# A change to a kernel

A Trainium2 kernel in Tile for eight cores. Each change is traced through the code before it is run; then its result is given, and at the end why.

## The inputs

From the reference program:

~~~python
D_MODEL = 1024
BATCH = 1
SEQ = 1024
DEPTH = 2
GRID_W = 64
CTX_LEN = 256
HEAD_DIM = 64
N_Q_HEADS = 8
N_KV_HEADS = 2
Q_PER_KV = N_Q_HEADS // N_KV_HEADS
ATTN_WIDTH = N_Q_HEADS * HEAD_DIM
KV_WIDTH = N_KV_HEADS * HEAD_DIM
N_FOURIER_GROUPS = 8
FOURIER_GROUP_DIM = 64
FOURIER_WIDTH = N_FOURIER_GROUPS * FOURIER_GROUP_DIM
MIX_WIDTH = ATTN_WIDTH + FOURIER_WIDTH
IN_WIDTH = ATTN_WIDTH + 2 * KV_WIDTH + FOURIER_WIDTH
WINDOW = 128
BLOCK = 128
FFN_HIDDEN = -(-8 * D_MODEL // (3 * 256)) * 256
ROPE_THETA = 10000.0
ROPE_PAIRS_PER_AXIS = HEAD_DIM // 4
RMS_EPS = 1e-6
N_MOD = 6
NEG_INF = -1e30
kernel_name = 'hybrid_fourier_windowed_gqa_dit_block'
_drawn_inputs = setup_float32
def setup_float32(seed: int = 0) -> dict:
    key = jax.random.key(0)
    ks = jax.random.split(key, 17)
    f32 = jnp.float32
    D = D_MODEL
    def nrm(k, shape, s):
        return jax.random.normal(k, shape, f32) * s
    return {
        'x': nrm(ks[0], (BATCH, SEQ, D), 1.0),
        'c': nrm(ks[1], (BATCH, D), 1.0),
        'ctx': nrm(ks[2], (BATCH, CTX_LEN, D), 1.0),
        'c_ctx': nrm(ks[3], (D,), 1.0),
        'w_ada': nrm(ks[4], (DEPTH, D, N_MOD * D), 0.5 * D ** -0.5),
        'b_ada': nrm(ks[5], (DEPTH, N_MOD * D), 0.02),
        'norm_pre_mix': 1.0 + nrm(ks[6], (DEPTH, D), 0.05),
        'norm_post_mix': 1.0 + nrm(ks[7], (DEPTH, D), 0.05),
        'norm_pre_ffn': 1.0 + nrm(ks[8], (DEPTH, D), 0.05),
        'norm_post_ffn': 1.0 + nrm(ks[9], (DEPTH, D), 0.05),
        'w_in': nrm(ks[10], (DEPTH, D, IN_WIDTH), D ** -0.5),
        'w_out': nrm(ks[11], (DEPTH, MIX_WIDTH, D), MIX_WIDTH ** -0.5),
        'w_fourier': nrm(ks[12], (DEPTH, N_FOURIER_GROUPS, FOURIER_GROUP_DIM, FOURIER_GROUP_DIM), FOURIER_GROUP_DIM ** -0.5),
        'sink': nrm(ks[13], (DEPTH, N_Q_HEADS), 0.5),
        'w_gate': nrm(ks[14], (DEPTH, D, FFN_HIDDEN), D ** -0.5),
        'w_up': nrm(ks[15], (DEPTH, D, FFN_HIDDEN), D ** -0.5),
        'w_down': nrm(ks[16], (DEPTH, FFN_HIDDEN, D), FFN_HIDDEN ** -0.5),
    }
def setup_float32(seed=0):
    import zlib
    import numpy as np
    out = dict(_drawn_inputs(seed))
    spreads = {}
    factors = {'norm_pre_mix': 2.73, 'norm_post_mix': 2.752, 'norm_post_ffn': 2.807, 'sink': 64.0}
    for name, (base, spread) in spreads.items():
        noise = np.random.default_rng([zlib.crc32(name.encode()), seed]).standard_normal(out[name].shape)
        drawn = base * np.exp(spread * noise) if base else spread * noise
        out[name] = __import__('jax').numpy.asarray(drawn.astype(out[name].dtype))
    for name, factor in factors.items():
        out[name] = (out[name] * factor).astype(out[name].dtype)
    return out
def setup_inputs():
    return {k: jnp.asarray(v).astype(jnp.bfloat16) for k, v in setup_float32(0).items()}
~~~

## The kernel

This version passes the check below. Parts that the changes do not touch are left out, as marked.

~~~python
import numpy as np
import ml_dtypes
import concourse.bass as bass
from concourse import mybir
BF = mybir.dt.bfloat16
F32 = mybir.dt.float32
I32 = mybir.dt.int32
AF = mybir.ActivationFunctionType
OP = mybir.AluOpType
AX = mybir.AxisListType
G8 = [list(range(8))]
D, S, C = 1024, 1024, 256
NX, NC = 128, 32
T0 = NX + NC
HID = 2816
NH = HID // 128
EPS = 1e-6
MS = {mybir.EngineType.PE, mybir.EngineType.Activation, mybir.EngineType.DVE}
CT = slice(NX - NC, NX)
ALL = ("core_a", "core_b", "hbm")
O_COS, O_SIN, O_MASK, O_ID, O_SW, O_C64, O_CSC, O_CS = 0, 128, 256, 512, 640, 768, 1024, 1152
NCONST = O_CS + 2048
def input_shard_spec():
    return {
        "x": (None, ALL, None),
        "ctx": (None, ALL, None),
        "w_ada": (None, ALL, None),
        "c": (None, ALL),
        "c_ctx": (ALL,),
    }
def build_consts():
# ... lines 32 to 45 left out
        sl = slice(64 * g, 64 * g + 64)
        c64[sl, 0, sl] = np.cos(ang64) / 8
        c64[sl, 1, sl] = -np.sin(ang64) / 8
    for r in range(8):
# ... lines 50 to 56 left out
        mp = np.where(q[None, :] >= q[:, None], 0.0, -1e30)
# ... lines 58 to 67 left out
        for a in range(2):
            n = a * 128 + p
            k = r * 32 + np.arange(32)
            ang = 2 * np.pi * ((n[:, None] * k[None, :]) % 256) / 256
            out[r, :, O_CSC + a * 64:O_CSC + a * 64 + 32] = np.cos(ang) / 16
            out[r, :, O_CSC + a * 64 + 32:O_CSC + a * 64 + 64] = np.sin(ang) / 16
        for b in range(8):
            n = b * 128 + p
            ang = 2 * np.pi * ((n[:, None] * t[None, :]) % 1024) / 1024
            o = O_CS + b * 256
            out[r, :, o:o + 128] = np.cos(ang) / 32
            out[r, :, o + 128:o + 256] = np.sin(ang) / 32
    return out.astype(bf)
def kernel(tc, ins, outs):
    nc = tc.nc
    out = outs[0]
    V, A, P, PE, SP = nc.vector, nc.scalar, nc.gpsimd, nc.tensor, nc.sync
    cd = nc.inline_tensor(build_consts(), name="core_consts")
    with (
        tc.sbuf_pool(name="cst", bufs=1) as cst,
        tc.sbuf_pool(name="wts", bufs=1) as wts,
        tc.sbuf_pool(name="chk", bufs=18) as chk,
        tc.sbuf_pool(name="act", bufs=1) as act,
        tc.sbuf_pool(name="tmp", bufs=3) as tmp,
        tc.psum_pool(name="pm", bufs=4) as pm,
        tc.psum_pool(name="pb", bufs=2) as pb,
    ):
        pid_s = SP.partition_id()
        pid_v = V.partition_id()
        start = tc.manual_schedule(engines=MS)
        start.__enter__()
        cc_ = act.tile([128, 2], BF, name="cc")
        A.dma_start(out=cc_[:, 0:1], in_=ins["c"].rearrange("o p -> p o"))
        A.dma_start(out=cc_[:, 1:2], in_=ins["c_ctx"].rearrange("(p o) -> p o", o=1))
        xr = act.tile([128, 1024], BF, name="xr")
        cr = act.tile([128, 1024], BF, name="cr")[CT]
        rows = act.tile([64, 128], BF, name="rows")
        browsx = act.tile([96, 128], BF, name="brows")
        def load_norm(i, nm):
            A.dma_start(out=rows[16 * i:16 * i + 16, :], in_=ins[nm].rearrange("l (k p) -> (l k) p", p=128))
        A.dma_start(out=browsx[:], in_=ins["b_ada"].rearrange("l (k p) -> (l k) p", p=128))
        load_norm(0, "norm_pre_mix")
        sink = act.tile([128, 16], BF, name="sink")
        P.memset(sink[:], 0.0)
        K = cst.tile([128, O_CS], BF, name="K")
        CS = cst.tile([128, 8, 256], BF, name="CS")
        wf = [cst.tile([128, 4, 128], BF, name=f"wf{l}") for l in range(2)]
        ident = K[:, O_ID:O_ID + 128]
        wdma, hold = [], []
        def wload(eng, o, i):
            ins_ = eng.dma_start(out=o, in_=i)
            wdma.append(ins_)
            if hold:
                tc.add_manual_dep(
                    ins_.ins, hold[-1].ins.name,
                    mybir.DependencyInfo(mybir.DependencyClass.Sync, mybir.DependencyReason.DATA),
                    reason="the exchange goes first")
            if len(wdma) > 3:
                tc.add_manual_dep(
                    ins_.ins, wdma[-4].ins.name,
                    mybir.DependencyInfo(mybir.DependencyClass.Sync, mybir.DependencyReason.DATA),
                    reason="bound the weight loads in flight")
            return ins_
        def load_ada(l, j):
            t = chk.tile([128, 2048], BF, name="chunk")
            wload(SP, t[:], ins["w_ada"][l, :, 2048 * j:2048 * j + 2048])
            return t
        def load_win(l):
            t = wts.tile([128, 8, 1280], BF, name="win")
            for c0, c1 in ((512, 1280), (0, 512)):
                for h in range(2):
                    wload(SP, t[:, 4 * h:4 * h + 4, c0:c1],
                          ins["w_in"][l, h * 512:(h + 1) * 512, c0:c1].rearrange("(k p) n -> p k n", p=128))
            return t
        def load_wout(l):
            t = wts.tile([128, 8, 1024], BF, name="wout")
            w = ins["w_out"][l]
            for g in range(2):
                wload(SP, t[64 * g:64 * g + 64, 0:4, :],
                      w[256 * g:256 * g + 256, :].rearrange("(j p) n -> p j n", p=64))
            for h in range(2):
                wload(SP, t[:, 4 + 2 * h:6 + 2 * h, :],
                      w[512 + 256 * h:768 + 256 * h, :].rearrange("(k p) n -> p k n", p=128))
            return t
        def load_gu(l, js):
            gu = []
            for j in js:
                pair = []
                for nm in ("w_gate", "w_up"):
                    t = chk.tile([128, 2048], BF, name="chunk")
                    tv = t[:].rearrange("p (k n) -> p k n", k=8)
                    wload(SP, tv, ins[nm][l, :, j * 256:(j + 1) * 256].rearrange("(k p) n -> p k n", p=128))
                    pair.append(tv)
                gu.append(pair)
            return gu
        def load_dn(l):
            dn = []
            for q in range(4):
                part = []
                for k0, kn in ((0, 8), (8, 8), (16, 6)):
                    t = chk.tile([128, 2048], BF, name="chunk")
                    tv = t[:].rearrange("p (k n) -> p k n", k=8)
                    wload(SP, tv[:, 0:kn, :], ins["w_down"][l, k0 * 128:(k0 + kn) * 128, q * 256:(q + 1) * 256]
                          .rearrange("(k p) n -> p k n", p=128))
                    part.append(tv)
                dn.append(part)
            return dn
        adaA = load_ada(0, 0)
        SP.dma_start(out=K[:], in_=cd[bass.ds(pid_s, 1), :, 0:O_CS].rearrange("o p f -> (o p) f"))
        SP.dma_start(out=xr[:], in_=ins["x"][0])
        SP.dma_start(out=cr, in_=ins["ctx"][0])
        win = load_win(0)
        SP.dma_start(out=CS[:], in_=cd[bass.ds(pid_s, 1), :, O_CS:].rearrange("o p (b f) -> (o p) b f", b=8))
        ones = cst.tile([128, 128], BF, name="ones")
        P.memset(ones[:], 1.0)
        onerow = cst.tile([128, 128], BF, name="onerow")
        P.memset(onerow[:], 0.0)
        P.memset(onerow[0:1, :], 1.0)
        qz = cst.tile([128, 8, NX], BF, name="qz")
        P.memset(qz[:], 0.0)
        qzc = cst.tile([128, 2, 4, NC], BF, name="qzc")
        P.memset(qzc[:], 0.0)
        zeros = cst.tile([128, 128], BF, name="zeros")
# ... lines 191 to 193 left out
        sc = cst.tile([128, 2], BF, name="sc")
# ... lines 195 to 197 left out
        def nrm(i, l):
            return vecs[:, 16 * i + 8 * l:8 + 16 * i + 8 * l]
        def fill(n):
            t = pm.tile([128, 512], F32, name="mm")
            for _ in range(n):
                PE.matmul(t[:], zeros[:], K[:, 0:512], start=True, stop=True)
        modA = act.tile([128, 16, 2], F32, name="modA")
        evA = act.tile([128, 8, 32], F32, name="evA")
        modB = act.tile([128, 80, 2], F32, name="modB")
        evB = act.tile([128, 8, 160], F32, name="evB")
        mod = cst.tile([128, 96, 2], F32, name="mod")
        def bias(i0, n):
            return vecb[:, i0:i0 + n].unsqueeze(2).broadcast_to([128, n, 2])
        def allgather(dst, src, pat):
            with tc.collective(replica_groups=G8, shared_outs=[dst], sems=1) as cc:
                (recv,) = cc.sems
                inc = cc.remote_dma_broadcast_einops(dst, src, remote_sem=recv, repeat=pat)
                cc.wait_inc(recv, inc, acquire=[dst])
        def mod_add(i0, n, ev):
            m = mod[:, i0:i0 + n, :]
            V.tensor_reduce(out=m.rearrange("p a b -> p (a b)"), in_=ev.rearrange("p r f -> p f r"), axis=AX.X, op=OP.add)
            V.tensor_tensor(out=m, in0=m, in1=bias(i0, n), op=OP.add)
        def mod_prep(l, parts=(0, 1)):
            m = mod[:, 48 * l:48 * l + 48, :]
            r = {"sh1": m[:, 0:8, :], "sh2": m[:, 24:32, :]}
            for nm, isc, ini in ((("gsc1", 8, 0),) if 0 in parts else ()) + ((("gsc2", 32, 2),) if 1 in parts else ()):
                t = cst.tile([128, 8, 2], F32, name=f"{nm}_{l}")
                V.tensor_scalar(out=t[:], in0=m[:, isc:isc + 8, :], scalar1=1.0, scalar2=None, op0=OP.add)
                V.tensor_tensor(out=t[:], in0=t[:], in1=nrm(ini, l).unsqueeze(2).broadcast_to([128, 8, 2]), op=OP.mult)
                r[nm] = t
            if 1 not in parts:
                return r
            for nm, ig, ini in (("gg1", 16, 1), ("gg2", 40, 3)):
                t = cst.tile([128, 8, 2], F32, name=f"{nm}_{l}")
                V.tensor_tensor(out=t[:], in0=m[:, ig:ig + 8, :], in1=nrm(ini, l).unsqueeze(2).broadcast_to([128, 8, 2]), op=OP.mult)
                q = cst.tile([128, 8, 2, 2], BF, name=f"{nm}q_{l}")
                P.memset(q[:], 1.0)
                V.tensor_tensor(out=q[:, :, :, 1], in0=t[:], in1=t[:], op=OP.mult)
                r[nm] = (t, q)
            return r
        def mod_a():
            psA = pm.tile([128, 16, 2], F32, name="mm")
            for i in range(16):
                PE.matmul(psA[:, i, :], adaA[:, 128 * i:128 * i + 128], sc[:], start=True, stop=True)
            V.tensor_copy(out=modA[:], in_=psA[:])
            allgather(evA[:], modA[:].rearrange("p a b -> p (a b)"), "R p f -> S p R f")
        mod_a()
        X = act.tile([128, 8, T0], F32, name="X")
        for h in range(2):
            pt = pm.tile([128, 4, T0], BF, name="mm")
            for k in range(4):
                kk = 4 * h + k
                PE.transpose(pt[:, k, 0:NX], xr[:, kk * 128:(kk + 1) * 128], ident)
                PE.transpose(pt[:, k, NX:T0], cr[:, kk * 128:(kk + 1) * 128], K[CT, O_ID + NX - NC:O_ID + NX])
            V.tensor_copy(out=X[:, 4 * h:4 * h + 4, :], in_=pt[:])
        vecs = cst.tile([128, 64], F32, name="vecs")
        vecb = cst.tile([128, 96], F32, name="vecb")
        pv = pm.tile([128, 256], BF, name="mm")
        PE.transpose(pv[:, 0:96], browsx[:], ident[0:96, 0:96])
        PE.transpose(pv[:, 128:192], rows[:], ident[0:64, 0:64])
        V.tensor_copy(out=vecb[:], in_=pv[:, 0:96])
        V.tensor_copy(out=vecs[:], in_=pv[:, 128:192])
        identf = cst.tile([128, 128], F32, name="identf")
        V.tensor_copy(out=identf[:], in_=ident)
        onesf = cst.tile([128, 128], F32, name="onesf")
        P.memset(onesf[:], 1.0)
        def colzero(ps, n, first=True):
            PE.matmul(ps[:, 0:n], zeros[:], ones[:, 0:n], start=first, stop=not first)
        def colsum(ps, j, t, rx, rc):
            w = rx.shape[-1]
            PE.matmul(ps[:, j:j + w], t[:, 0:NX], rx, start=False, stop=False)
            if rc is not None:
                PE.matmul(ps[:, 3 + j:3 + j + w], t[:, NC:T0], rc, start=False, stop=False)
        epsc = cst.tile([128, 1], F32, name="epsc")
        P.memset(epsc[:], EPS)
        one = cst.tile([1, 1], F32, name="one")
        P.memset(one[:], 1.0)
        def act_table(func, after):
            junk = tmp.tile([1, 1], F32, name="junk")
            A.activation(junk[:], after, func, scale=0.0, bias=one[:])
        def rsqrt(dst, src, scale):
            s_ = tmp.tile([128, 2], F32, name="rq_s")
            w = src.shape[-1]
            A.activation(s_[:, 0:w], src, AF.Sqrt, scale=scale, bias=epsc[:])
            V.reciprocal(out=dst, in_=s_[:, 0:w])
            return s_
        def bcast(ps, r, ctx):
            dg = tmp.tile([128, T0], F32, name="dg")
            V.tensor_scalar(out=dg[:, 0:NX], in0=identf[:], scalar1=r[:, 0:1], scalar2=None, op0=OP.mult)
            if ctx:
                V.tensor_scalar(out=dg[:, NX:T0], in0=identf[:, CT], scalar1=r[:, 1:2], scalar2=None, op0=OP.mult)
            t = T0 if ctx else NX
            PE.matmul(ps[:, 0:t], onesf[:], dg[:, 0:t], start=True, stop=True)
            return ps
        def norm_k(h, k, rb, t, g, s):
            tn = tmp.tile([128, T0], F32, name="tn")
            V.tensor_tensor(out=tn[:, 0:t], in0=X[:, k, 0:t], in1=rb[:, 0:t], op=OP.mult)
            A.activation(h[:, k, 0:NX], tn[:, 0:NX], AF.Identity, bias=s[:, k, 0:1], scale=g[:, k, 0:1])
            if t > NX:
                P.tensor_scalar(out=h[:, k, NX:T0], in0=tn[:, NX:T0], scalar1=g[:, k, 1:2], scalar2=s[:, k, 1:2],
                                op0=OP.mult, op1=OP.add)
        def norm_mod(rb, t, g, s):
            h = act.tile([128, 8, T0], BF, name="h")
            for k in range(8):
                norm_k(h, k, rb, t, g, s)
            return h
        sxx = act.tile([128, 2], F32, name="sxx")
        P.memset(sxx[:], 1.0)
        sqj = act.tile([128, 8, T0], BF, name="yg")[:].rearrange("p a b -> p (a b)")[:, 0:1024]
        A.activation(sqj, xr[:], AF.Square, scale=1.0 / 32, accum_out=sxx[:, 0:1])
        A.activation(sqj[CT, :], cr, AF.Square, scale=1.0 / 32, accum_out=sxx[CT, 1:2])
        r0 = tmp.tile([128, 2], F32, name="rcol")
        s0 = rsqrt(r0[:], sxx[:], 1.0)
        act_table(AF.Exp, s0[0:1, 0:1])
        rb0 = pb.tile([128, 2, 512], F32, name="big")
        bcast(rb0[:, 0], r0, True)
        mod_add(0, 16, evA[:])
        mp = mod_prep(0, (0,))
        h = norm_mod(rb0[:, 0], T0, mp["gsc1"], mp["sh1"])
        A.dma_start(out=sink[0:1, :], in_=ins["sink"].rearrange("l h -> (l h)").unsqueeze(0))
        for l in range(2):
            for g in range(2):
                A.dma_start(out=wf[l][64 * g:64 * g + 64, :, 64 * g:64 * g + 64],
                            in_=ins["w_fourier"][l].rearrange("(q g) c d -> g c q d", g=2)[g])
        FA = [cst.tile([128, 4, 256], BF, name=f"FA{l}") for l in range(2)]
        def fourier_channel(l):
            for s in range(2):
                ps = pm.tile([128, 4, 128], F32, name="mm")
                PE.matmul(ps[:], K[:, O_C64 + 128 * s:O_C64 + 128 * s + 128], wf[l][:], start=True, stop=True)
                (A.copy if s else V.tensor_copy)(out=FA[l][:, :, 128 * s:128 * s + 128], in_=ps[:])
        start.__exit__(None, None, None)
        def resid(l, t, ytiles, gg, nxt, table):
            ctx = t == T0
            gt, gq = gg
            yg = act.tile([128, 8, T0], BF, name="yg")
            st = pm.tile([128, 6], F32, name="mm")
            colzero(st, 6)
            pend = []
            def sums():
                o, sq, xy = pend.pop(0)
                colsum(st, 0, sq, gq[:, o, 0, :], gq[:, o, 1, :] if ctx else None)
                colsum(st, 2, xy, ones[:, 0:1], ones[:, 0:1] if ctx else None)
            for o in range(8):
# ... lines 341 to 343 left out
                sq = tmp.tile([128, T0], BF, name="sq")
# ... lines 345 to 348 left out
                xy = tmp.tile([128, T0], BF, name="xy")
# ... lines 350 to 355 left out
            m = tmp.tile([128, 2, 3], F32, name="mcol")
            r1 = tmp.tile([128, 2], F32, name="rcol")
            s1 = tmp.tile([128, 2], F32, name="rq_s")
            A.activation(s1[:], st[:, 0:6:3], AF.Sqrt, scale=1.0 / D, bias=epsc[:])
            rbt = pb.tile([128, 2, 512], F32, name="big")
            r1b, r2b = rbt[:, 0], rbt[:, 1]
            stv = st[:].rearrange("p (a b) -> p a b", a=2)
            V.tensor_scalar(out=m[:, :, 1], in0=stv[:, :, 1], scalar1=1.0 / D, scalar2=None, op0=OP.mult)
            V.tensor_scalar(out=m[:, :, 2], in0=stv[:, :, 2], scalar1=2.0 / D, scalar2=None, op0=OP.mult)
            V.reciprocal(out=r1[:], in_=s1[:])
            a = tmp.tile([128, 2], F32, name="acol")
            r2 = tmp.tile([128, 2], F32, name="rcol")
            for c in range(2 if ctx else 1):
                V.scalar_tensor_tensor(out=a[:, c:c + 1], in0=m[:, c, 1:2], scalar=r1[:, c:c + 1], in1=m[:, c, 2:3], op0=OP.mult, op1=OP.add)
                V.scalar_tensor_tensor(out=sxx[:, c:c + 1], in0=a[:, c:c + 1], scalar=r1[:, c:c + 1], in1=sxx[:, c:c + 1], op0=OP.mult, op1=OP.add)
            fill(5)
            bcast(r1b, r1, ctx)
            cw = 2 if ctx else 1
            s2 = rsqrt(r2[:, 0:cw], sxx[:, 0:cw], 1.0)
            act_table(table, s2[0:1, 0:1])
            fill(2)
            bcast(r2b, r2, ctx)
            fill(12)
            g, sh = nxt
            h = act.tile([128, 8, T0], BF, name="h")
            def upd(k, eng):
                yr = tmp.tile([128, T0], F32, name="tn")
                V.tensor_tensor(out=yr[:, 0:t], in0=yg[:, k, 0:t], in1=r1b[:, 0:t], op=OP.mult)
                eng.tensor_tensor(out=X[:, k, 0:t], in0=yr[:, 0:t], in1=X[:, k, 0:t], op=OP.add)
            upd(0, V)
            norm_k(h, 0, r2b, t, g, sh)
            for k in (1, 3, 5):
                upd(k, P)
                upd(k + 1, V)
                norm_k(h, k, r2b, t, g, sh)
                norm_k(h, k + 1, r2b, t, g, sh)
            upd(7, V)
            norm_k(h, 7, r2b, t, g, sh)
            return h
        def layer(l, win, wout, gu, dn, mp, h):
            ctxq = l == 0
            t = T0 if ctxq else NX
            wl = win
            pay1 = act.tile([128, 320], BF, name="pay1")
            pay2 = act.tile([128, 640], BF, name="pay2")
            ev1 = act.tile([128, 10, 320], BF, name="ev1")
            ev2 = act.tile([128, 8, 640], BF, name="ev2")
            nu = 640 if ctxq else 512
            P.memset(ev1[:, 0, 0:256], 0.0)
            P.memset(ev1[:, 9, 0:256], 0.0)
            if True:
                with tc.collective(replica_groups=G8, shared_outs=[ev1[:, 1:9, :], ev2[:, :, 0:nu]], sems=2) as cc:
                    pk = pm.tile([128, T0], F32, name="mm")
                    pvv = pm.tile([128, 128], F32, name="mm")
                    pvc = pm.tile([128, NC], F32, name="mm")
                    pu = pm.tile([128, 512], F32, name="mm")
# ... lines 412 to 418 left out
                    ksb = tmp.tile([128, NX], BF, name="ksb")
                    A.copy(out=ksb[:], in_=pk[:, 0:NX])
                    V.tensor_copy(out=pay1[:, 256:288], in_=pk[:, NX:T0])
                    psw = pm.tile([128, NX], F32, name="mm")
                    PE.matmul(psw[:], K[:, O_SW:O_SW + 128], ksb[:], start=True, stop=True)
                    A.copy(out=pay1[:, 128:256], in_=pvv[:])
                    V.tensor_copy(out=pay1[:, 288:320], in_=pvc[:])
                    t1 = tmp.tile([128, NX], BF, name="kt1")
                    V.tensor_tensor(out=t1[:], in0=ksb[:], in1=K[:, O_COS:O_COS + 128], op=OP.mult)
                    t2 = tmp.tile([128, NX], BF, name="kt2")
                    V.tensor_tensor(out=t2[:], in0=psw[:], in1=K[:, O_SIN:O_SIN + 128], op=OP.mult)
                    V.tensor_tensor(out=pay1[:, 0:128], in0=t1[:], in1=t2[:], op=OP.add)
                    inc1 = cc.remote_dma_broadcast_einops(ev1[:, 1:9, :], pay1[:], remote_sem=cc.sems[0], repeat="R p f -> S p R f")
                    PE.matmul(pu[:], h[:, 7, 0:NX], wl[:, 7, 768:1280], start=False, stop=True)
                    A.copy(out=pay2[:, 0:512], in_=pu[:])
                    if ctxq:
                        pc = pm.tile([128, 4, NC], F32, name="mm")
# ... lines 436 to 443 left out
                if l == 0:
                    adaB = [load_ada(0, 1), load_ada(0, 2)] + [load_ada(1, j) for j in range(3)]
                    wout = load_wout(0)
                    gu = load_gu(0, range(NH // 2))
# ... lines 448 to 450 left out
                pq = pb.tile([128, 4, 256], F32, name="big")
# ... lines 452 to 454 left out
                qsb = act.tile([128, 4, T0], BF, name="qsb")
# ... lines 456 to 469 left out
                pqs = pm.tile([128, 4, NX], F32, name="mm")
                PE.matmul(pqs[:], K[:, O_SW:O_SW + 128], qsb[:, :, 0:NX], start=True, stop=True)
                qt = act.tile([128, 4, NX], BF, name="qt")
                q1 = act.tile([128, 4, NX], BF, name="q1")
# ... lines 474 to 484 left out
                mixT = act.tile([128, 8, T0], BF, name="mixT")
                nb = act.tile([128, 2, 256], BF, name="nb")
                V.tensor_copy(out=nb[:, 0:1, :], in_=ev1[:, bass.ds(pid_v, 1), 0:256])
                V.tensor_copy(out=nb[:, 1:2, :], in_=ev1[:, bass.ds(pid_v + 2, 1), 0:256])
                vcT = act.tile([128, 2, 128], BF, name="vcT")
                V.tensor_copy(out=vcT[:].rearrange("p a (r c) -> p (a r) c", r=4), in_=ev1[:, 1:9, 288:320])
                vc = act.tile([128, 2, 128], BF, name="vc")
                vblk = [nb[:, 0, 128:256], nb[:, 1, 128:256], vc[:, 0, :], vc[:, 1, :], pay1[:, 128:256]]
                PT = act.tile([128, 5120], BF, name="hid")[:].rearrange("p (b h q) -> p b h q", b=5, h=8)
                ngm = act.tile([128, 8], F32, name="ngm")
                rsm = act.tile([128, 8], F32, name="rsm")
                Ps, ps_ = {}, {}
                def scores(hd):
                    ps = ps_[hd] = pb.tile([128, 1024], F32, name="big")
                    q_ = qz[:, hd, :]
                    PE.matmul(ps[:, 0:256], q_, nb[:, :, 0:128], start=True, stop=False)
                    PE.matmul(ps[:, 0:256], ident, K[:, O_MASK:O_MASK + 256], start=False, stop=True)
                    PE.matmul(ps[:, 256:512], q_, ev1[:, 1:9, 256:288], start=True, stop=True)
                    PE.matmul(ps[:, 512:640], q_, pay1[:, 0:128], start=True, stop=True)
                    PE.matmul(ps[:, 640:641], onerow[:], sink[:, 8 * l + hd:8 * l + hd + 1], start=True, stop=True)
                def softmax(hd):
                    ps = ps_.pop(hd)
                    V.tensor_reduce(out=ngm[:, hd:hd + 1], in_=ps[:, 0:641], axis=AX.X, op=OP.max, negate=True)
                    Pm = Ps[hd] = tmp.tile([128, 642], BF, name="Pm")
                    A.activation(Pm[:, 0:641], ps[:, 0:641], AF.Exp, bias=ngm[:, hd:hd + 1], accum_out=rsm[:, hd:hd + 1])
                def flip(hd):
                    pt = pm.tile([128, 5, NX], BF, name="mm")
                    Pm = Ps.pop(hd)
                    for b in range(5):
                        PE.transpose(pt[:, b, :], Pm[:, b * 128:(b + 1) * 128], ident)
                    V.tensor_copy(out=PT[:, :, hd, :], in_=pt[:])
                fs = {}
                fo = {}
                def four_t(q):
                    pt = pm.tile([128, 256], F32, name="mm")
                    for r in range(8):
                        PE.matmul(pt[:], ev2[:, r, q * 128:(q + 1) * 128], CS[:, r, :], start=(r == 0), stop=(r == 7))
                    ts = fs[q] = tmp.tile([128, 256], BF, name="fts")
                    A.copy(out=ts[:], in_=pt[:])
                def four_c(q):
                    if q == 0:
                        fo["pf"] = pm.tile([128, 4, NX], F32, name="mm")
                    pf, ts = fo["pf"], fs.pop(q)
                    PE.matmul(pf[:, q, :], FA[l][:, q, 0:128], ts[:, 0:128], start=True, stop=False)
                    PE.matmul(pf[:, q, :], FA[l][:, q, 128:256], ts[:, 128:256], start=False, stop=True)
                if ctxq:
                    sk = act.tile([128, 8, NC], BF, name="sk")
                    V.tensor_copy(out=sk[:], in_=sink[:, 0:8].unsqueeze(2).broadcast_to([128, 8, NC]))
                    rcx = act.tile([128, 2, 64], BF, name="rcx")
                    PTc = act.tile([128, 2, 2, 128], BF, name="PTc")
                    pcs = []
                    uc = act.tile([128, 1024], BF, name="cr")[:].rearrange("p (q a c) -> p q a c", q=4, a=2)
                    ysb = act.tile([128, 2, 4, 256], BF, name="ysb")
                def ctx_scores(g):
                    ps = pm.tile([128, 257], F32, name="mm")
                    PE.matmul(ps[:, 0:256], qzc[:, g].rearrange("p a b -> p (a b)"), ev1[:, 1:9, 256:288], start=True, stop=True)
                    PE.matmul(ps[:, 256:257], sk[:, 4 * g:4 * g + 4, :].rearrange("p a b -> p (a b)"), ones[:, 0:1], start=True, stop=True)
                    nm = tmp.tile([128, 1], F32, name="nmc")
                    rs = tmp.tile([128, 1], F32, name="rsc")
                    V.tensor_reduce(out=nm[:], in_=ps[:], axis=AX.X, op=OP.max, negate=True)
                    pc_ = tmp.tile([128, 258], BF, name="pc_")
                    A.activation(pc_[:, 0:257], ps[:], AF.Exp, bias=nm[:], accum_out=rs[:])
                    V.reciprocal(out=rs[:], in_=rs[:])
                    V.tensor_copy(out=rcx[:, g, :], in_=rs[:].broadcast_to([128, 64]))
                    pcs.append(pc_)
                def ctx_flip(g):
                    pt = pm.tile([128, 2, 128], BF, name="mm")
                    for a in range(2):
                        PE.transpose(pt[:, a, :], pcs[g][:, a * 128:(a + 1) * 128], ident)
                    V.tensor_copy(out=PTc[:, g], in_=pt[:])
                def ctx_channel(a):
                    py = pb.tile([128, 4, 256], F32, name="big")
                    for q in range(4):
                        PE.matmul(py[:, q, :], uc[:, q, a, :], FA[l][:, q, :], start=True, stop=True)
                    if a:
                        V.tensor_copy(out=ysb[:, a], in_=py[:])
                    else:
                        A.copy(out=ysb[:, a], in_=py[:])
                if ctxq:
                    for q in range(4):
                        P.tensor_copy(out=uc[:, q].rearrange("p a (r c) -> p (a r) c", r=4),
# ... lines 566 to 570 left out
                pvt = pm.tile([128, 2, 128], BF, name="mm")
                for a in range(2):
                    PE.transpose(pvt[:, a, :], vcT[:, a, :], ident)
                V.tensor_copy(out=vc[:], in_=pvt[:])
                for i in range(8):
# ... lines 576 to 581 left out
                    if 3 <= i <= 6:
                        four_c(i - 3)
                    if ctxq and i in (4, 5):
                        ctx_scores(i - 4)
                    if ctxq and i in (6, 7):
                        ctx_flip(i - 6)
                    if i == 5:
                        act_table(AF.Sqrt, one[:])
                V.tensor_copy(out=mixT[:, 4:8, 0:NX], in_=fo["pf"][:])
                rec = act.tile([128, 8], F32, name="rec")
                V.reciprocal(out=rec[:], in_=rsm[:])
                rx = act.tile([128, 4, 2, 64], BF, name="rx")
                V.tensor_copy(out=rx[:], in_=rec[:].rearrange("p (g j) -> p j g", g=2).unsqueeze(3).broadcast_to([128, 4, 2, 64]))
                if ctxq:
                    ctx_channel(0)
                    ctx_channel(1)
                pav = pm.tile([128, 4, NX], F32, name="mm")
                for g in range(2):
                    for b in range(5):
                        PE.matmul(pav[64 * g:64 * g + 64], vblk[b][:, 64 * g:64 * g + 64], PT[:, b, 4 * g:4 * g + 4, :],
                                  start=(b == 0), stop=(b == 4))
                prb = pm.tile([128, 4, NX], F32, name="mm")
                for j in range(4):
                    PE.matmul(prb[:, j, :], rx[:, j].rearrange("p g d -> p (g d)"), ident, start=True, stop=True)
                rbs = act.tile([128, 1024], BF, name="xr")[:].bitcast(F32).rearrange("p (j q) -> p j q", j=4)
                A.copy(out=rbs, in_=prb[:])
                V.tensor_tensor(out=mixT[:, 0:4, 0:NX], in0=pav[:], in1=rbs, op=OP.mult)
                if ctxq:
                    psB = pm.tile([128, 80, 2], F32, name="mm")
                    for i in range(80):
                        PE.matmul(psB[:, i, :], adaB[i // 16][:, 128 * (i % 16):128 * (i % 16) + 128], sc[:], start=True, stop=True)
                    V.tensor_copy(out=modB[:], in_=psB[:])
                    allgather(evB[:], modB[:].rearrange("p a b -> p (a b)"), "R p f -> S p R f")
                    pfc = pm.tile([128, 4, NC], F32, name="mm")
                    for q in range(4):
                        for a in range(2):
                            for s in range(2):
                                PE.matmul(pfc[:, q, :], ysb[:, a, q, 128 * s:128 * s + 128],
                                          K[:, O_CSC + 64 * a + 32 * s:O_CSC + 64 * a + 32 * s + 32],
                                          start=(a == 0 and s == 0), stop=(a == 1 and s == 1))
                    V.tensor_copy(out=mixT[:, 4:8, NX:T0], in_=pfc[:])
                    pr = pm.tile([128, 128], F32, name="mm")
                    for g in range(2):
                        PE.matmul(pr[64 * g:64 * g + 64], rcx[:, g, :], ident, start=True, stop=True)
                    prs = act.tile([128, 128], F32, name="prs")
                    A.copy(out=prs[:], in_=pr[:])
                    pa = pm.tile([128, 128], F32, name="mm")
                    for g in range(2):
                        gs = slice(64 * g, 64 * g + 64)
                        for a in range(2):
                            PE.matmul(pa[gs], vc[:, a, gs], PTc[:, g, a, :], start=(a == 0), stop=(a == 1))
                    V.tensor_tensor(out=mixT[:, 0:4, NX:T0], in0=pa[:].rearrange("p (j c) -> p j c", j=4),
                                    in1=prs[:].rearrange("p (j c) -> p j c", j=4), op=OP.mult)
            if l == 0:
                mod_add(16, 80, evB[:])
                mp = mod_prep(0)
            def ymix(o, wo=wout, m=mixT, t=t):
                py = pm.tile([128, T0], F32, name="mm")
                for n, k in enumerate((4, 5, 6, 7, 0, 1, 2, 3)):
                    PE.matmul(py[:, 0:t], wo[:, k, o * 128:(o + 1) * 128], m[:, k, 0:t], start=(n == 0), stop=(n == 7))
                return py
            hf = resid(l, t, ymix, mp["gg1"], (mp["gsc2"], mp["sh2"]), AF.Silu)
            if l == 0:
                win = load_win(1)
                wout = load_wout(1)
                mp1 = mod_prep(1)
            if l == 1:
                xt_ = act.tile([128, 8, 160], F32, name="evB")[:].rearrange("p a b -> p (a b)")
                gb_ = act.tile([128, 2, 4, 256], BF, name="ysb")[:].rearrange("p a b c -> p (a b c)")
            def final_prep(k):
                sl = slice(128 * k, 128 * k + 128)
                dk = tmp.tile([128, 128], BF, name="ksb")
                V.tensor_scalar(out=dk[:], in0=ident, scalar1=mp["gg2"][0][:, k, 0:1], scalar2=None, op0=OP.mult)
                pt = pm.tile([128, 2, 128], F32, name="mm")
                PE.matmul(pt[:, 0, :], ones[:], dk[:], start=True, stop=True)
                PE.transpose(pt[:, 1, :], X[:, k, 0:NX], identf[:])
                A.copy(out=gb_[:, sl], in_=pt[:, 0, :])
                V.tensor_copy(out=xt_[:, sl], in_=pt[:, 1, :])
            hid = act.tile([128, 5120], BF, name="hid")[:, 0:NH * T0].rearrange("p (i t) -> p i t", i=NH)
            for i in range(NH):
                wg, wu = gu[i // 2]
                cs = slice((i % 2) * 128, (i % 2) * 128 + 128)
                pg = pb.tile([128, 2, 512], F32, name="big")
                order = [(k, w) for k in range(8) for w in range(2)] if i == 0 else [(k, w) for w in range(2) for k in range(8)]
                for k, w in order:
                    PE.matmul(pg[:, w, 0:t], (wg, wu)[w][:, k, cs], hf[:, k, 0:t], start=(k == 0), stop=(k == 7))
                sg = tmp.tile([128, T0], BF, name="sg")
                A.activation(sg[:, 0:t], pg[:, 0, 0:t], AF.Silu)
                V.tensor_tensor(out=hid[:, i, 0:t], in0=sg[:, 0:t], in1=pg[:, 1, 0:t], op=OP.mult)
                if l == 1 and 4 <= i < 12:
                    final_prep(i - 4)
            act_table(AF.Sqrt, one[:])
            def yffn(o, dn=dn, t=t):
                py = pm.tile([128, T0], F32, name="mm")
                for i in range(NH):
                    PE.matmul(py[:, 0:t], dn[o // 2][i // 8][:, i % 8, (o % 2) * 128:(o % 2) * 128 + 128], hid[:, i, 0:t],
                              start=(i == 0), stop=(i == NH - 1))
                return py
            if l == 0:
                gg2 = mp["gg2"]
                gu = load_gu(1, range(4))
                return win, wout, gu, None, mp1, resid(l, t, yffn, gg2, (mp1["gsc1"], mp1["sh1"]), AF.Exp)
            yg = act.tile([128, 8, T0], BF, name="yg")[:].rearrange("p a b -> p (a b)")
            ss = tmp.tile([128, 4], F32, name="ss")
            ygt = X[:].rearrange("p a b -> p (a b)")
            for q in range(4):
                sl = slice(256 * q, 256 * q + 256)
                py = pm.tile([128, 256], F32, name="mm")
                for i in range(NH):
                    PE.matmul(py[:], hid[:, i, 0:NX], dn[q][i // 8][:, i % 8, :], start=(i == 0), stop=(i == NH - 1))
                A.activation(yg[:, sl], py[:], AF.Square, accum_out=ss[:, q:q + 1])
                V.tensor_tensor(out=ygt[:, sl], in0=py[:], in1=gb_[:, sl], op=OP.mult)
            s1 = tmp.tile([128, 2], F32, name="rq_s")
# ... lines 695 to 697 left out
            mine = act.tile([128, 1024], BF, name="xr")
# ... lines 699 to 705 left out
        every = wts.tile([128, 8, 1024], BF, name="wout")
# ... lines 707 to 711 left out
~~~

## The check

Each version is built for the chip and then run in the instruction-level simulator with its race detector on. The run must end, and the outputs must be finite and agree with the reference within bounds. A version can fail by a data race, a semaphore race, a deadlock, NaN or inf, wrong values, a read of memory that it has not written, or a refusal by the build. The simulator fills memory that was never written with NaN and refuses most reads of bytes that still belong to an earlier tile. Tile gives a tile its slot at its first write; tiles of one tag take their slots in the order in which the code first writes them, while other ready work may be reordered; a deadlock over slots is found when the kernel is built.

## Change 1, to the kernel above

~~~diff
--- before.py
+++ after.py
@@ -89,6 +89,8 @@
         tc.sbuf_pool(name="chk", bufs=18) as chk,
         tc.sbuf_pool(name="act", bufs=1) as act,
         tc.sbuf_pool(name="tmp", bufs=3) as tmp,
+        tc.sbuf_pool(name="two", bufs=2) as two,
+        tc.sbuf_pool(name="ring", bufs=4) as ring,
         tc.psum_pool(name="pm", bufs=4) as pm,
         tc.psum_pool(name="pb", bufs=2) as pb,
     ):
@@ -105,6 +107,12 @@
         browsx = act.tile([96, 128], BF, name="brows")
         def load_norm(i, nm):
             A.dma_start(out=rows[16 * i:16 * i + 16, :], in_=ins[nm].rearrange("l (k p) -> (l k) p", p=128))
+        one = cst.tile([1, 1], F32, name="one")
+        P.memset(one[:], 1.0)
+        def act_table(func, after):
+            junk = tmp.tile([1, 1], F32, name="junk")
+            A.activation(junk[:], after, func, scale=0.0, bias=one[:])
+        act_table(AF.Silu, one[:])
         A.dma_start(out=browsx[:], in_=ins["b_ada"].rearrange("l (k p) -> (l k) p", p=128))
         load_norm(0, "norm_pre_mix")
         sink = act.tile([128, 16], BF, name="sink")
@@ -134,10 +142,11 @@
             return t
         def load_win(l):
             t = wts.tile([128, 8, 1280], BF, name="win")
-            for c0, c1 in ((512, 1280), (0, 512)):
-                for h in range(2):
-                    wload(SP, t[:, 4 * h:4 * h + 4, c0:c1],
-                          ins["w_in"][l, h * 512:(h + 1) * 512, c0:c1].rearrange("(k p) n -> p k n", p=128))
+            for c0, c1, n in ((512, 1280, 4), (0, 512, 2)):
+                kn = 8 // n
+                for h in range(n):
+                    wload(SP, t[:, kn * h:kn * h + kn, c0:c1],
+                          ins["w_in"][l, h * kn * 128:(h + 1) * kn * 128, c0:c1].rearrange("(k p) n -> p k n", p=128))
             return t
         def load_wout(l):
             t = wts.tile([128, 8, 1024], BF, name="wout")
@@ -270,11 +279,6 @@
                 PE.matmul(ps[:, 3 + j:3 + j + w], t[:, NC:T0], rc, start=False, stop=False)
         epsc = cst.tile([128, 1], F32, name="epsc")
         P.memset(epsc[:], EPS)
-        one = cst.tile([1, 1], F32, name="one")
-        P.memset(one[:], 1.0)
-        def act_table(func, after):
-            junk = tmp.tile([1, 1], F32, name="junk")
-            A.activation(junk[:], after, func, scale=0.0, bias=one[:])
         def rsqrt(dst, src, scale):
             s_ = tmp.tile([128, 2], F32, name="rq_s")
             w = src.shape[-1]
@@ -282,7 +286,7 @@
             V.reciprocal(out=dst, in_=s_[:, 0:w])
             return s_
         def bcast(ps, r, ctx):
-            dg = tmp.tile([128, T0], F32, name="dg")
+            dg = two.tile([128, T0], F32, name="dg")
             V.tensor_scalar(out=dg[:, 0:NX], in0=identf[:], scalar1=r[:, 0:1], scalar2=None, op0=OP.mult)
             if ctx:
                 V.tensor_scalar(out=dg[:, NX:T0], in0=identf[:, CT], scalar1=r[:, 1:2], scalar2=None, op0=OP.mult)
@@ -290,7 +294,7 @@
             PE.matmul(ps[:, 0:t], onesf[:], dg[:, 0:t], start=True, stop=True)
             return ps
         def norm_k(h, k, rb, t, g, s):
-            tn = tmp.tile([128, T0], F32, name="tn")
+            tn = ring.tile([128, T0], F32, name="tn")
             V.tensor_tensor(out=tn[:, 0:t], in0=X[:, k, 0:t], in1=rb[:, 0:t], op=OP.mult)
             A.activation(h[:, k, 0:NX], tn[:, 0:NX], AF.Identity, bias=s[:, k, 0:1], scale=g[:, k, 0:1])
             if t > NX:
@@ -310,7 +314,9 @@
         s0 = rsqrt(r0[:], sxx[:], 1.0)
         act_table(AF.Exp, s0[0:1, 0:1])
         rb0 = pb.tile([128, 2, 512], F32, name="big")
+        fill(4)
         bcast(rb0[:, 0], r0, True)
+        fill(8)
         mod_add(0, 16, evA[:])
         mp = mod_prep(0, (0,))
         h = norm_mod(rb0[:, 0], T0, mp["gsc1"], mp["sh1"])
@@ -372,25 +378,36 @@
             bcast(r1b, r1, ctx)
             cw = 2 if ctx else 1
             s2 = rsqrt(r2[:, 0:cw], sxx[:, 0:cw], 1.0)
-            act_table(table, s2[0:1, 0:1])
             fill(2)
             bcast(r2b, r2, ctx)
             fill(12)
             g, sh = nxt
             h = act.tile([128, 8, T0], BF, name="h")
+            r1s = two.tile([128, T0], BF, name="r1s")
+            A.copy(out=r1s[:, 0:t], in_=r1b[:, 0:t])
+            act_table(table, s2[0:1, 0:1])
             def upd(k, eng):
-                yr = tmp.tile([128, T0], F32, name="tn")
-                V.tensor_tensor(out=yr[:, 0:t], in0=yg[:, k, 0:t], in1=r1b[:, 0:t], op=OP.mult)
+                yr = tmp.tile([128, T0], BF, name="yr")
+                V.tensor_tensor(out=yr[:, 0:t], in0=yg[:, k, 0:t], in1=r1s[:, 0:t], op=OP.mult)
                 eng.tensor_tensor(out=X[:, k, 0:t], in0=yr[:, 0:t], in1=X[:, k, 0:t], op=OP.add)
+            def nk(k):
+                norm_k(h, k, r2b, t, g, sh)
+            upd(2, P)
             upd(0, V)
-            norm_k(h, 0, r2b, t, g, sh)
-            for k in (1, 3, 5):
-                upd(k, P)
-                upd(k + 1, V)
-                norm_k(h, k, r2b, t, g, sh)
-                norm_k(h, k + 1, r2b, t, g, sh)
-            upd(7, V)
-            norm_k(h, 7, r2b, t, g, sh)
+            upd(1, V)
+            nk(0)
+            upd(5, P)
+            nk(1)
+            nk(2)
+            upd(3, V)
+            nk(3)
+            upd(7, P)
+            upd(4, V)
+            nk(4)
+            nk(5)
+            upd(6, V)
+            nk(6)
+            nk(7)
             return h
         def layer(l, win, wout, gu, dn, mp, h):
             ctxq = l == 0
@@ -423,9 +440,9 @@
                     PE.matmul(psw[:], K[:, O_SW:O_SW + 128], ksb[:], start=True, stop=True)
                     A.copy(out=pay1[:, 128:256], in_=pvv[:])
                     V.tensor_copy(out=pay1[:, 288:320], in_=pvc[:])
-                    t1 = tmp.tile([128, NX], BF, name="kt1")
+                    t1 = two.tile([128, NX], BF, name="kt1")
                     V.tensor_tensor(out=t1[:], in0=ksb[:], in1=K[:, O_COS:O_COS + 128], op=OP.mult)
-                    t2 = tmp.tile([128, NX], BF, name="kt2")
+                    t2 = two.tile([128, NX], BF, name="kt2")
                     V.tensor_tensor(out=t2[:], in0=psw[:], in1=K[:, O_SIN:O_SIN + 128], op=OP.mult)
                     V.tensor_tensor(out=pay1[:, 0:128], in0=t1[:], in1=t2[:], op=OP.add)
                     inc1 = cc.remote_dma_broadcast_einops(ev1[:, 1:9, :], pay1[:], remote_sem=cc.sems[0], repeat="R p f -> S p R f")
@@ -542,7 +559,7 @@
                     nm = tmp.tile([128, 1], F32, name="nmc")
                     rs = tmp.tile([128, 1], F32, name="rsc")
                     V.tensor_reduce(out=nm[:], in_=ps[:], axis=AX.X, op=OP.max, negate=True)
-                    pc_ = tmp.tile([128, 258], BF, name="pc_")
+                    pc_ = two.tile([128, 258], BF, name="pc_")
                     A.activation(pc_[:, 0:257], ps[:], AF.Exp, bias=nm[:], accum_out=rs[:])
                     V.reciprocal(out=rs[:], in_=rs[:])
                     V.tensor_copy(out=rcx[:, g, :], in_=rs[:].broadcast_to([128, 64]))
@@ -587,7 +604,14 @@
                         ctx_flip(i - 6)
                     if i == 5:
                         act_table(AF.Sqrt, one[:])
-                V.tensor_copy(out=mixT[:, 4:8, 0:NX], in_=fo["pf"][:])
+                    if ctxq and i == 6:
+                        psB = pm.tile([128, 80, 2], F32, name="mm")
+                        for c in range(80):
+                            PE.matmul(psB[:, c, :], adaB[c // 16][:, 128 * (c % 16):128 * (c % 16) + 128], sc[:], start=True, stop=True)
+                        V.tensor_copy(out=modB[:], in_=psB[:])
+                        allgather(evB[:], modB[:].rearrange("p a b -> p (a b)"), "R p f -> S p R f")
+                    if i == 6:
+                        V.tensor_copy(out=mixT[:, 4:8, 0:NX], in_=fo["pf"][:])
                 rec = act.tile([128, 8], F32, name="rec")
                 V.reciprocal(out=rec[:], in_=rsm[:])
                 rx = act.tile([128, 4, 2, 64], BF, name="rx")
@@ -595,23 +619,18 @@
                 if ctxq:
                     ctx_channel(0)
                     ctx_channel(1)
-                pav = pm.tile([128, 4, NX], F32, name="mm")
-                for g in range(2):
-                    for b in range(5):
-                        PE.matmul(pav[64 * g:64 * g + 64], vblk[b][:, 64 * g:64 * g + 64], PT[:, b, 4 * g:4 * g + 4, :],
-                                  start=(b == 0), stop=(b == 4))
                 prb = pm.tile([128, 4, NX], F32, name="mm")
                 for j in range(4):
                     PE.matmul(prb[:, j, :], rx[:, j].rearrange("p g d -> p (g d)"), ident, start=True, stop=True)
                 rbs = act.tile([128, 1024], BF, name="xr")[:].bitcast(F32).rearrange("p (j q) -> p j q", j=4)
                 A.copy(out=rbs, in_=prb[:])
-                V.tensor_tensor(out=mixT[:, 0:4, 0:NX], in0=pav[:], in1=rbs, op=OP.mult)
+                pav = pm.tile([128, 4, NX], F32, name="mm")
+                for g in range(2):
+                    gs = slice(64 * g, 64 * g + 64)
+                    for b in range(5):
+                        PE.matmul(pav[gs], vblk[b][:, gs], PT[:, b, 4 * g:4 * g + 4, :], start=(b == 0), stop=(b == 4))
+                    V.tensor_tensor(out=mixT[gs, 0:4, 0:NX], in0=pav[gs], in1=rbs[gs], op=OP.mult)
                 if ctxq:
-                    psB = pm.tile([128, 80, 2], F32, name="mm")
-                    for i in range(80):
-                        PE.matmul(psB[:, i, :], adaB[i // 16][:, 128 * (i % 16):128 * (i % 16) + 128], sc[:], start=True, stop=True)
-                    V.tensor_copy(out=modB[:], in_=psB[:])
-                    allgather(evB[:], modB[:].rearrange("p a b -> p (a b)"), "R p f -> S p R f")
                     pfc = pm.tile([128, 4, NC], F32, name="mm")
                     for q in range(4):
                         for a in range(2):
@@ -648,12 +667,13 @@
             if l == 1:
                 xt_ = act.tile([128, 8, 160], F32, name="evB")[:].rearrange("p a b -> p (a b)")
                 gb_ = act.tile([128, 2, 4, 256], BF, name="ysb")[:].rearrange("p a b c -> p (a b c)")
+                dk_ = act.tile([128, 1024], BF, name="cr")
+                for k in range(8):
+                    P.tensor_scalar(out=dk_[:, 128 * k:128 * k + 128], in0=ident, scalar1=mp["gg2"][0][:, k, 0:1], scalar2=None, op0=OP.mult)
             def final_prep(k):
                 sl = slice(128 * k, 128 * k + 128)
-                dk = tmp.tile([128, 128], BF, name="ksb")
-                V.tensor_scalar(out=dk[:], in0=ident, scalar1=mp["gg2"][0][:, k, 0:1], scalar2=None, op0=OP.mult)
                 pt = pm.tile([128, 2, 128], F32, name="mm")
-                PE.matmul(pt[:, 0, :], ones[:], dk[:], start=True, stop=True)
+                PE.matmul(pt[:, 0, :], ones[:], dk_[:, sl], start=True, stop=True)
                 PE.transpose(pt[:, 1, :], X[:, k, 0:NX], identf[:])
                 A.copy(out=gb_[:, sl], in_=pt[:, 0, :])
                 V.tensor_copy(out=xt_[:, sl], in_=pt[:, 1, :])
@@ -668,8 +688,8 @@
                 sg = tmp.tile([128, T0], BF, name="sg")
                 A.activation(sg[:, 0:t], pg[:, 0, 0:t], AF.Silu)
                 V.tensor_tensor(out=hid[:, i, 0:t], in0=sg[:, 0:t], in1=pg[:, 1, 0:t], op=OP.mult)
-                if l == 1 and 4 <= i < 12:
-                    final_prep(i - 4)
+                if l == 1 and 8 <= i < 16:
+                    final_prep(i - 8)
             act_table(AF.Sqrt, one[:])
             def yffn(o, dn=dn, t=t):
                 py = pm.tile([128, T0], F32, name="mm")
~~~

### Trace

1. Hunks in order.
 - Pools `two` (bufs 2) and `ring` (bufs 4) are added.
 - `one` and `act_table` move up front, and an early `act_table(AF.Silu, one[:])` is added.
 - `load_win` splits columns 512:1280 into four loads.
 - `dg`, `kt1`, `kt2`, `pc_` move from `tmp` to `two`; `tn` moves to `ring`.
 - `fill(4)` and `fill(8)` surround the first `bcast`.
 - `resid` gains `r1s` (bf16) and `yr` (bf16, `tmp`), a new order of `upd`/`nk`, and a later table load.
 - `psB`, `modB`, the `evB` gather and the copy of `pf` move into the loop at i == 6.
 - `prb` goes before `pav`, and `pav` is read in two halves.
 - `dk_` takes tag `cr`; `final_prep` runs at i = 8..15.

2. Early names. `one` is written by `P.memset(one[:], 1.0)` before `A.activation(junk[:], after, func, scale=0.0, bias=one[:])`; the input is also `one`, so both operands hold data. The pools `cst` and `tmp` are open by then. Tile places the wait from GpSimd to ScalarE.

3. `load_win`. For (512, 1280, 4), kn = 2: h=0 writes k 0:2 from rows 0:256, h=1 writes k 2:4 from rows 256:512, h=3 writes k 6:8 from rows 768:1024. For (0, 512, 2), kn = 4: rows 0:512 and 512:1024. All eight k blocks are covered in both column ranges. The chain through `wdma[-4]` always names an earlier load, so two more loads cannot make a cycle.

4. Does the extra growth overflow SBUF? Bytes per partition, rounding each tile to 32.
 - Before, `tmp` held dg 640, tn 640, kt1 256, kt2 256, pc_ 544 in three slots: 7008.
 - After: `two` holds 2·(640+320+256+256+544) = 4032, `ring` 4·640 = 2560, `yr` 3·320 = 960: 7552. Growth is 544.
 - Visible `cst`: 19168. `wts`: 20480 + 16384 = 36864. `chk`: 18·4096 = 73728. Visible `act`: about 66112. The rest of `tmp` (junk, rq_s, rcol, mcol, acol, nmc, rsc, ss at 32; sq, xy, sg at 320; ksb 256; Pm 1312; fts 512) is 3296·3 = 9888.
 - Sum after: 19168+36864+73728+66112+9888+7552 = 213312. The Trainium skill's SBUF page gives about 208 KiB (212992) usable after the DMA scratch.
 - With true sizes instead of 32-byte rounding, small tiles give back about 816, so the sum is about 212496.
 The two readings fall on both sides of the limit, and left-out lines may hold further tiles. The exact total therefore cannot be formed, and this remains an open risk, not a finding.

5. Fewer slots: can two live tiles collide? `pc_` has two slots; `ctx_scores(0)` at i = 4 and `ctx_scores(1)` at i = 5 fill both, and `ctx_flip` reads them at i = 6 and 7. No third is made, since layer 1 skips them. `dg` is used twice per `resid`, each read by its matmul. `kt1`, `kt2` are one per layer. Two slots suffice.

6. First `fill` calls. Each takes one `mm` slot, written by PE and never read. The earlier `mm` tiles `psA`, `pt` twice and `pv` each have their VectorE copies issued ahead of the `dg` writes. PE order is fill(4), bcast, fill(8); the VectorE copies those slots need depend on earlier PE work only.

7. The new order in `resid`. `upd` goes 2, 0, 1, then nk 0, upd 5, nk 1, nk 2, upd 3, nk 3, upd 7, upd 4, nk 4, nk 5, upd 6, nk 6, nk 7. Every k from 0 to 7 gets one `upd` before its `nk`; none is missing or doubled.
 Slots of `yr`: the first trip takes three (2, 0, 1). The fourth, upd 5, needs a slot of the first three, freed by an add issued earlier. The last, upd 6, needs an earlier add too. `tn` in `ring`: nk 4 reuses nk 0's slot after its ScalarE and GpSimd readers. All waits point backwards in program order, so there is no circle.

8. Operands in `resid`. `A.copy(out=r1s[:, 0:t], in_=r1b[:, 0:t])` reads PSUM on ScalarE and writes bf16 in SBUF; it comes after `bcast(r1b, r1, ctx)`. GpSimd adds `yr` (bf16, SBUF) to `X` (fp32, SBUF): no PSUM operand. In layer 1, t = 128 and only 0:128 of `r1s` and `yr` are read, the range written.
 Does bf16 spoil the values? `yg` was already bf16; the factor and the product each add one bf16 rounding, while `X` stays fp32. That is an error of the order of bf16 itself, not a structural one.

9. `psB` at i == 6. `sc`, `adaB` (l = 0 only) and `modB` exist before. The inner loop uses `c`, so `i` is untouched: c = 0 reads `adaB[0]` columns 0:128, c = 79 reads `adaB[4]` columns 1920:2048. 80·2·4 = 640 bytes fit one bank. Each matmul is a complete start/stop group on its own columns, so clearing bits loses no sum.
 Slots: `pf` is held from i = 3. At i = 6 `four_c(3)` completes it, `ctx_flip(0)` uses one tile with a copy behind it, then `psB` takes one. `psB` is released by its copy into `modB`, which does not wait for `pf`. One held slot leaves three of four turning over. Lines 576 to 581 are left out; nothing printed holds another tile across that point.

10. Gather earlier: who relied on its old place? `mod_add(16, 80, evB[:])` still follows, after `cc.wait_inc(recv, inc, acquire=[dst])`. All cores run the same order. `adaB` loads precede the `gu` loads on the SP queue, and `gu` tiles that need `adaB` slots wait on `psB`, which is now earlier. The removed block took no other wait with it.

11. `V.tensor_copy(out=mixT[:, 4:8, 0:NX], in_=fo["pf"][:])` at i == 6: `four_c` runs for i = 3..6, so q = 3 is written just above, in both layers.

12. `pav` halves. g = 0 writes partitions 0:64, VectorE reads them, g = 1 starts on 64:128 of the same bank. By the Trainium skill's PSUM page, `first_mm` clears only the quadrants written and different quadrants do not collide; Tile also orders same-bank pairs. The operands `pav[gs]`, `rbs[gs]`, `mixT[gs]` start at the same partition, and only one is in PSUM. `rbs` is written by `A.copy` before.

13. `dk_`. Tag `cr` was last `uc` in layer 0, read by `ctx_channel`. In layer 1 eight GpSimd writes fill columns 0:1024 from SBUF operands, with the fp32 scalar from `gg2`. `final_prep(0)` at i = 8 reads 0:128; `final_prep(7)` at i = 15 reads 896:1024, inside NH = 22. `gb_` and `xt_` are still filled before the final q loop; `X` is overwritten as `ygt` later, behind the transposes.

14. Weighing: no certain fault was met. The riskiest new access is `psB` while `pf` is unfinished business on the pool; it closes with `V.tensor_copy(out=modB[:], in_=psB[:])`. The leading residual is the SBUF total of step 4, which would be a refusal at build; the move of five tags to narrower pools keeps growth to 544 bytes. The forecast is a pass, with space as the main doubt.

Verdict before the run: it passes the check (chance of passing: 72 in 100).

### Result

The version was refused by the build.

~~~text
ValueError: Not enough space for pool "ring" with 2.5 kb per partition, max_allocated=0 in MemoryType.SB. There was 2.03125 kb per partition left
Pool allocated at kernel.py:103
~~~

## Trying a fix

Step 4 names this fault and leaves it open. At pool `ring`, four `tn` slots of 640 bytes are the 2.5 kb (2560); 2.03125 kb (2080) was left, so 480 are missing. Its growth of 544 implies 64 spare before. `kt1` and `kt2`, written once per layer, need no second slot: `act` returns 512.

~~~diff
--- before.py
+++ after.py
@@ -441,7 +441,7 @@
                     A.copy(out=pay1[:, 128:256], in_=pvv[:])
                     V.tensor_copy(out=pay1[:, 288:320], in_=pvc[:])
-                    t1 = two.tile([128, NX], BF, name="kt1")
+                    t1 = act.tile([128, NX], BF, name="kt1")
                     V.tensor_tensor(out=t1[:], in0=ksb[:], in1=K[:, O_COS:O_COS + 128], op=OP.mult)
-                    t2 = two.tile([128, NX], BF, name="kt2")
+                    t2 = act.tile([128, NX], BF, name="kt2")
                     V.tensor_tensor(out=t2[:], in0=psw[:], in1=K[:, O_SIN:O_SIN + 128], op=OP.mult)
                     V.tensor_tensor(out=pay1[:, 0:128], in0=t1[:], in1=t2[:], op=OP.add)
~~~

Pool `two` shrinks by 1024 bytes and `act` grows by 512, so 2592 bytes are left for the 2560 of `ring`, 32 to spare. In layer 1 the single slots of `kt1` and `kt2` wait for the VectorE add of layer 0, which lies far behind and waits for nothing later. `tn` keeps four slots. The main doubt is a second fault hidden by the refusal, such as a slot conflict around `psB` near left-out lines. Chance of passing: 83 in 100.

The patched version passed the check.

The run confirms that `kt1` and `kt2` in `act` free enough for `ring`; the patched version was not run on a chip. The patch cures the shortage for the check. It gives up the second slot of those two tags, so layer 1's writes wait for layer 0's add. The doubt about `psB` near left-out lines was a guess; this run brought out no such conflict. Moving `r1s` alone would return only 320 bytes.

## Why change 1 failed

In this kernel a tag takes its padded tile size times the `bufs` of its pool, and the SBUF pools, all open at once, lie side by side, so all of them together must fit in a partition. The language rule pads each SBUF tile to 32 bytes per partition. Before the change only the 64 spare bytes kept the kernel inside the limit; the new slots took more than that.

On a chip. The build refuses this version, so no program exists and nothing reaches a chip.

The trace in hindsight. Step 4 reached the place and then talked itself out of it. Its padded sum, 213312, recounts correctly from the printed tiles and is already about 500 bytes above the about 212,800 usable. It was then set aside with "With true sizes instead of 32-byte rounding, small tiles give back about 816", although every SBUF tile is padded to 32 bytes per partition, so nothing is given back. Left-out tiles could only add to the sum. That padded total should have been the finding, not "an open risk, not a finding".

Step 14 then ranked this doubt below a pass, reasoning that the move to narrower pools "keeps growth to 544 bytes". Small growth is no defence where the padded total leaves less than that. Its count of "five tags" was also false: `dg`, `kt1`, `kt2` and `pc_` went to fewer slots, which saves 1696 bytes, while `tn` went from three slots to four and `r1s` and `yr` are new, which costs 640 + 640 + 960 = 2240. The same padded count without the change gives 212768, which fits, so the limit lay inside the change's own growth. The patched version takes 512 bytes of that growth back.

To carry over. When a change splits a pool or adds tags to a kernel already near the SBUF limit, add the padded slots of every printed tile and compare with the usable bytes. Where the SBUF pools are all open at once and no tile takes `offset=`, a printed sum above the limit is a finding, because unseen tiles can only raise it.
